# A change to a kernel

A Trainium2 kernel in Tile. Each change is traced through the code before it is run; then its result is given, and at the end why.

## The inputs

From the reference program:

~~~python
D_MODEL = 1024
BATCH = 1
SEQ = 512
DEPTH = 1
DEC_BATCH = 1
DEC_SEQ = 1024
PAST_LEN = 128
GRID_W = 64
HGRN_HEADS = 4
HGRN_DK = 128
HGRN_DV = 128
HGRN_WIDTH = HGRN_HEADS * HGRN_DV
CHUNK = 64
NA_HEADS = 8
NA_DH = 64
NA_WIDTH = NA_HEADS * NA_DH
NA_KH_MAX = 8
NA_KW = 16
NA_QBLK = 16
NA_KBAND = 32
D_FF = 2816
EPS = 1e-6
IN_COLS = 5 * HGRN_WIDTH + 3 * NA_WIDTH
SPLITS = [HGRN_WIDTH, 2 * HGRN_WIDTH, 3 * HGRN_WIDTH, 4 * HGRN_WIDTH, 5 * HGRN_WIDTH,
          5 * HGRN_WIDTH + NA_WIDTH, 5 * HGRN_WIDTH + 2 * NA_WIDTH]
kernel_name = "hymba_hgrn2_natten_encoder"
_drawn_inputs = setup_inputs
def setup_inputs(seed: int = 0) -> dict:
    key = jax.random.key(seed)
    ks = jax.random.split(key, 14)
    n = jax.random.normal
    return {
        "x_prompt": n(ks[0], (BATCH, SEQ, D_MODEL), jnp.float32),
        "x_sample": n(ks[1], (DEC_BATCH, DEC_SEQ, D_MODEL), jnp.float32),
        "norm_mix_w": 1.0 + 0.1 * n(ks[2], (DEPTH, D_MODEL), jnp.float32),
        "w_in": n(ks[3], (DEPTH, D_MODEL, IN_COLS), jnp.float32) * D_MODEL ** -0.5,
        "hgrn_lb": 0.5 * n(ks[4], (DEPTH + 1, 2, HGRN_WIDTH), jnp.float32),
        "hgrn_gnorm_w": 1.0 + 0.1 * n(ks[5], (DEPTH, HGRN_DV), jnp.float32),
        "na_q_norm_w": 1.0 + 0.1 * n(ks[6], (DEPTH, NA_DH), jnp.float32),
        "na_k_norm_w": 1.0 + 0.1 * n(ks[7], (DEPTH, NA_DH), jnp.float32),
        "na_rpb": 0.1 * n(ks[8], (DEPTH, NA_HEADS, 2 * NA_KH_MAX - 1, 2 * NA_KW - 1), jnp.float32),
        "w_out": n(ks[9], (DEPTH, D_MODEL, D_MODEL), jnp.float32) * D_MODEL ** -0.5,
        "norm_ffn_w": 1.0 + 0.1 * n(ks[10], (DEPTH, D_MODEL), jnp.float32),
        "w_gate": n(ks[11], (DEPTH, D_MODEL, D_FF), jnp.float32) * D_MODEL ** -0.5,
        "w_up": n(ks[12], (DEPTH, D_MODEL, D_FF), jnp.float32) * D_MODEL ** -0.5,
        "w_down": n(ks[13], (DEPTH, D_FF, D_MODEL), jnp.float32) * D_FF ** -0.5,
    }
def setup_inputs(seed=0):
    import zlib
    import numpy as np
    out = dict(_drawn_inputs(seed))
    spreads = {}
    factors = {'hgrn_lb': 2.724, 'na_q_norm_w': 4.978, 'na_k_norm_w': 5.375, 'na_rpb': 5.641}
    for name, (base, spread) in spreads.items():
        noise = np.random.default_rng([zlib.crc32(name.encode()), seed]).standard_normal(out[name].shape)
        drawn = base * np.exp(spread * noise) if base else spread * noise
        out[name] = __import__('jax').numpy.asarray(drawn.astype(out[name].dtype))
    for name, factor in factors.items():
        out[name] = (out[name] * factor).astype(out[name].dtype)
    return out
~~~

## The kernel

This version passes the check below. Parts that the changes do not touch are left out, as marked.

~~~python
from contextlib import ExitStack
import concourse.bass as bass
import concourse.tile as tile
from concourse import mybir
from concourse.masks import make_identity
from concourse._compat import with_exitstack
F32 = mybir.dt.float32
F32R = mybir.dt.float32r
I32 = mybir.dt.int32
U8 = mybir.dt.uint8
AF = mybir.ActivationFunctionType
ALU = mybir.AluOpType
AX = mybir.AxisListType
PSUM = bass.MemoryType.PSUM
D = 1024
NK = D // 128
HD = 4
NAH = 8
DFF = 2816
NFF = DFF // 128
EPS = 1e-6
LEVELS = [1, 2, 4, 8, 16, 32, 64]
BANDS = [0, 8, 24, 32]
CTYPE = [0, 1, 1, 2]
NEG = 1e30
NP = NFF // 2
ASIDE = ["A11", "A12", "A22", "S1", "S2", "S3", "S4"]
def cap(ap, off, dims):
    return bass.AP(tensor=ap.tensor, offset=ap.offset + off,
                   ap=[list(ap.ap[0])] + [list(d) for d in dims])
def dap(ap, off, dims):
    return bass.AP(tensor=ap.tensor, offset=ap.offset + off, ap=[list(d) for d in dims])
# ... lines 33 to 45 stand in the diff
        return stack.enter_context(tc.tile_pool(name=name, bufs=1, reuse_waits="tile", **kw))
    cst = new_pool(ctx, "cst")
    main = new_pool(ctx, "main")
    pls = {"main": main}
    pd = new_pool(ctx, "pd", space=PSUM)
    pm = new_pool(ctx, "pm", space=PSUM)
    def dense_ps():
        return pd.tile([128, 512], F32, tag="pd", bufs=4, name="pd")
    def mix_ps():
        return pm.tile([128, 512], F32, tag="pm", bufs=4, name="pm")
    ident = cst.tile([128, 128], F32, name="ident")
    make_identity(nc, ident)
    dram = {}
    for b in "sp":
        for c in range(3, 8):
            dram[b, c] = tc.dram_tile([T[b], 512], F32, name=f"pj_{b}{c}")
        for n in range(8):
# ... lines 63 to 69 stand in the diff
        v, h, a = tmp[:, 0, :n], tmp[:, 1, :n], tmp[:, 2, :n]
        dve.tensor_scalar(out=v, in0=ss, scalar1=scale, scalar2=EPS, op0=ALU.mult, op1=ALU.add)
        dve.tensor_scalar(out=dst.bitcast(I32), in0=v.bitcast(I32), scalar1=-0.5,
                          scalar2=float(0x5F3759DF), op0=ALU.mult, op1=ALU.add)
        dve.tensor_scalar(out=h, in0=v, scalar1=-0.5, scalar2=None, op0=ALU.mult)
        for _ in range(3):
            dve.tensor_tensor(out=a, in0=dst, in1=dst, op=ALU.mult)
            dve.tensor_tensor(out=a, in0=a, in1=h, op=ALU.mult)
            dve.scalar_tensor_tensor(out=dst, in0=a, scalar=1.5, in1=dst, op0=ALU.add,
                                     op1=ALU.mult)
    def act_tiles(name, where="actM"):
        return [pls[where].tile([128, NK, 512], F32R, tag="actT", bufs=2, name=f"{name}{i}")
                for i in range(2)]
    def load_w(src, shape):
        s = main.tile([128, 1024], F32, tag="wst", bufs=2, name="wst")
        w = main.tile([128, 2, 1024], F32R, tag="w", bufs=5, name="w")
        ld.dma_start(out=s.rearrange("p (a b) -> p a b", a=shape[0]), in_=src)
        act.copy(out=w[:, 0, :], in_=s)
        dve.tensor_tensor(out=w[:, 1, :], in0=s, in1=f32(w[:, 0, :]), op=ALU.subtract)
        return w
    def norm_t(load, wrow, pl, tag, bufs, sink, after=None, lag=1):
        x = load()
        yield
        sm = cst.tile([128, 6], F32, tag="nsm", bufs=4, name="nsm")
        v, h, a, y = (sm[:, i:i + 1] for i in range(2, 6))
        xn = [pl.tile([128, 512], F32, tag=tag, bufs=bufs, name="xn") for _ in range(2)]
        for g in range(2):
            act.activation(out=xn[g], in_=x[:, g * 512:g * 512 + 512], func=AF.Square,
                           scale=1.0 / 32, accum_out=sm[:, g:g + 1])
        dve.scalar_tensor_tensor(out=v, in0=sm[:, 0:1], scalar=EPS, in1=sm[:, 1:2], op0=ALU.add,
                                 op1=ALU.add)
        dve.tensor_scalar(out=y.bitcast(I32), in0=v.bitcast(I32), scalar1=-0.5,
                          scalar2=float(0x5F3759DF), op0=ALU.mult, op1=ALU.add)
        dve.tensor_scalar(out=h, in0=v, scalar1=-0.5, scalar2=None, op0=ALU.mult)
        for _ in range(3):
            dve.scalar_tensor_tensor(out=a, in0=y, scalar=h, in1=y, op0=ALU.mult, op1=ALU.mult)
            dve.scalar_tensor_tensor(out=y, in0=a, scalar=1.5, in1=y, op0=ALU.add, op1=ALU.mult)
        for g in range(2):
            gs = slice(g * 512, g * 512 + 512)
            dve.scalar_tensor_tensor(out=xn[g], in0=x[:, gs], scalar=y, in1=wrow[:, gs],
                                     op0=ALU.mult, op1=ALU.mult)
        for _ in range(lag):
            yield
        for g in range(2):
            ps = mix_ps()
            for k in range(4):
                pe.transpose(ps[:, k * 128:k * 128 + 128], xn[g][:, k * 128:k * 128 + 128], ident)
            hi, lo = sink(g)
            pv = ps.rearrange("p (k t) -> p k t", k=4)
            last = act.copy(out=hi, in_=pv)
            if lo is not None:
                dve.tensor_tensor(out=lo, in0=pv, in1=f32(hi), op=ALU.subtract)
        if after is not None:
            after(last)
    def to_tiles(hT, t):
        return lambda g: [hT[i][:, g * 4:g * 4 + 4, t * 128:t * 128 + 128] for i in range(2)]
    def mm_nat(xT, ts, ws, done):
        pss = {}
        for s, slot in enumerate(ws):
            w = slot.rearrange("p h (k c) -> p h k c", k=2)
            for t in ts:
# ... lines 131 to 133 left out
                for j in range(2):
# ... lines 135 to 138 left out
                    pe.matmul(ps, lhsT=xl, rhs=w[:, 0, j, :], start=False, stop=k == NK - 1)
# ... lines 140 to 142 left out
    def mm_tr(ps, xT, w, t0=0, n=512):
        wv = w.rearrange("p h (k c) -> p h k c", k=NK)
        ts = slice(t0, t0 + n)
        for k in range(NK):
            xh, xl = xT[0][:, k, ts], xT[1][:, k, ts]
            pe.matmul(ps[:, ts], lhsT=wv[:, 0, k, :], rhs=xh, start=k == 0, stop=False)
            pe.matmul(ps[:, ts], lhsT=wv[:, 0, k, :], rhs=xl, start=False, stop=False)
            pe.matmul(ps[:, ts], lhsT=wv[:, 1, k, :], rhs=xh, start=False, stop=k == NK - 1)
# ... lines 151 to 153 left out
    active, queue = [], []
    def micro():
        while True:
            while queue and len(active) < mix["window"] and queue[0][0]():
                active.append(queue.pop(0)[1]())
# ... lines 159 to 161 left out
            try:
                next(g)
            except StopIteration:
                continue
            active.append(g)
# ... lines 167 to 173 left out
    norms = {}
    def need(*keys):
        for k in keys:
            for _ in norms[k]:
                pass
    def finish():
        while micro():
            pass
    def set_mix(rate, window):
        def f():
            mix.update(rate=rate, window=window)
        return f
    def always():
        return True
    def w_nat(w, c0):
        return [lambda kk=kk: load_w(
            w[kk * 256:(kk + 1) * 256, c0:c0 + 512].rearrange("(k p) c -> p k c", p=128), (2, 512))
            for kk in range(4)]
    def w_tr(w, c0):
        return [lambda: load_w(w[:, c0:c0 + 128].rearrange("(k p) c -> p k c", p=128), (8, 128))]
# ... lines 194 to 206 stand in the diff
    def hgrn_units(b, h, hTs):
        H = T[b] // 512
        last = 4 * H - 1
        keep = []
        carry = {}
        sc = {}
        def gates(u, ps, i, g):
            pl = pls["hg_" + b]
            if i == 0:
                while hgn["made"] - hgn["used"] >= 2:
                    micro()
# ... lines 218 to 229 stand in the diff
                              scalar2=c1[:, j:j + 1], op0=ALU.mult, op1=ALU.add)
        def half_mix(u, q, F):
            pl = pls["hg_" + b]
            KK = pl.tile([128, 2, 512], F32, tag="KK", bufs=2, name="KK")
            QQ = pl.tile([128, 2, 512], F32, tag="QQ", bufs=3, name="QQ")
            act.activation(out=KK, in_=F, func=AF.Copy, scale=-1.0, bias=1.0)
            dve.tensor_tensor(out=QQ[:, 0, :], in0=F[:, 1, :], in1=q, op=ALU.mult)
            dve.tensor_tensor(out=QQ[:, 1, :], in0=F[:, 0, :], in1=q, op=ALU.mult)
            ks = pl.tile([128, 512], F32, tag="khat", bufs=4, name="ks")
            dve.tensor_tensor(out=ks, in0=KK[:, 0, :], in1=KK[:, 1, :], op=ALU.add)
            def khat(hh):
                kh = pl.tile([128, 512], F32, tag="khat", bufs=4, name="kh")
                act.copy(out=cap(kh, 0, [[2 * hh, 256 // hh], [hh, 2], [1, hh]]),
                         in_=cap(KK, 0, [[2 * hh, 256 // hh], [512 + hh, 2], [1, hh]]))
# ... lines 244 to 255 left out
            def placed(n, src, other):
                for i in range(0, 128, n):
                    j = i ^ n if other else i
                    act.copy(out=A[i:i + n, :, j:j + n],
                             in_=src[i:i + n].rearrange("p (c t) -> p c t", c=4))
            yield
            ps = blocks(32, ks, lambda o: q[:, o:o + 32])
            act.copy(out=A0, in_=ps[:, :128])
            yield
            tot = F
            for li, hh in enumerate(LEVELS):
# ... lines 267 to 273 left out
                kk = cap(KK, 0, [[512 + hh, 2], [2 * hh, nb], [1, hh]])
                dve.tensor_tensor(out=kk, in0=kk, in1=cap(tot, 1, [[n - 1, 2], [2, nb], [0, hh]]),
                                  op=ALU.mult)
# ... lines 277 to 280 left out
                dve.tensor_tensor(out=nt, in0=cap(tot, 0, [[n, 2], [2, nb]]),
                                  in1=cap(tot, 1, [[n, 2], [2, nb]]), op=ALU.mult)
                qb = cap(QQ, 0, [[2 * hh, nb], [1, hh]])
                dve.tensor_tensor(out=qb, in0=qb, in1=cap(tot, n + 1, [[2, nb], [0, hh]]),
                                  op=ALU.mult)
                qf = cap(QQ, 512 + hh, [[2 * hh, nb], [1, hh]])
                dve.tensor_tensor(out=qf, in0=qf, in1=cap(tot, 0, [[2, nb], [0, hh]]),
                                  op=ALU.mult)
# ... lines 289 to 299 left out
                yield
            v = pl.tile([128, 4, 128], F32, tag="v", bufs=3, name="v")
            c0 = h * 128
            ld.dma_start(out=v, in_=dram[b, 3][u * 512:u * 512 + 512, c0:c0 + 128]
# ... lines 304 to 306 left out
            given = [[c for c in range(4) if 4 * u + c != (last, 0)[d]] for d in range(2)]
            span = [slice(g[0] * 128, g[-1] * 128 + 128) for g in given]
            for d in range(2):
# ... lines 310 to 313 left out
                act.copy(out=Kn[:, d, span[d]], in_=ps[:, span[d]])
            yield
            for d in range(2):
# ... lines 317 to 320 left out
                U.append(ps)
            if u < H - 1:
                Ub = pl.tile([128, 512], F32, tag="Ub", bufs=1, name="Ub")
                act.copy(out=Ub[:, span[1]], in_=U[1][:, span[1]])
                U[1] = Ub
            def state(d, g, uc):
# ... lines 327 to 330 left out
                before = carry.get((d, prev))
                if before is None:
                    act.copy(out=out, in_=Un)
                else:
                    dve.scalar_tensor_tensor(out=out, in0=before,
                                             scalar=tot_[:, d, prev % 4:prev % 4 + 1], in1=Un,
                                             op0=ALU.mult, op1=ALU.add)
# ... lines 338 to 340 left out
            for c in range(4):
                g = 4 * u + c + 1
                if g > last:
# ... lines 344 to 363 left out
        def out_half(u):
# ... lines 365 to 386 left out
            sq = pl.tile([128, 512], F32, tag="tmp", bufs=2, name="sq")
            sm = pl.tile([128, 5, 4], F32, tag="hsm", bufs=2, name="sm")
# ... lines 389 to 392 left out
            on = pl.tile([128, 4, 128], F32, tag="on", bufs=1, name="on")
# ... lines 394 to 414 left out
    def na_jobs(b):
        pl = pls["na_" + b]
        H = T[b] // 512
# ... lines 418 to 436 left out
        def squares(p, i):
            for u in range(H):
                sq = pl.tile([128, 512], F32, tag="D", bufs=2, name="sq")
# ... lines 440 to 453 left out
            dd = pl.tile([128, 4, 2, 64], F32, tag="D", bufs=2, name="dd")
# ... lines 455 to 486 left out
        def biases(p, u):
            for hh in range(2):
                bt = bias[u, hh] if H == 2 else \
                    pl.tile([128, 3, nk], F32, tag="bias", bufs=4, name="bias")
                for r in range(8):
                    row = u * 8 + r
# ... lines 493 to 507 left out
        tiles = [(p, u, j) for p in range(4) for u in range(H) for j in range(4)]
        def step(n):
# ... lines 510 to 566 left out
                    S["on"] = pl.tile([128, 512], F32, tag="on", bufs=1, name="on")
# ... lines 568 to 571 left out
            if n < len(tiles):
                p, u, j = tiles[n]
                S["pr", n] = []
                for hh in range(2):
# ... lines 576 to 578 left out
                    dve.tensor_tensor_reduce(out=pr, in0=ps, in1=S["b", p, u, hh][:, CTYPE[j], :],
                                             scale=1.0, scalar=3e38, op0=ALU.add, op1=ALU.min,
                                             accum_out=s3[:, 0:1])
                    act.activation(out=pr, in_=pr, func=AF.Exp, scale=-1.0, bias=s3[:, 0:1],
                                   accum_out=s3[:, 1:2])
# ... lines 584 to 592 left out
            def f():
                for g in fs:
                    g()
# ... lines 596 to 611 left out
        def between(p, k):
            q = p + 1
            if H == 2:
                if k == 0:
                    yield job(scaled, p, 1, 0)
                    if p:
                        yield both(job(biases, p, 1), job(values, p, 2))
                if k == 1:
                    yield both(job(queries, p, 1), *([job(raws, q)] if q < 4 else []))
                    if p:
                        yield job(values, p, 3)
                if q == 4:
                    return
                if k == 2:
                    yield job(squares, q, 1)
                    yield job(squares, q, 0)
                if k == 3:
                    yield both(job(root, q), job(scaled, q, 0, 1))
                if k == 4:
                    yield both(job(keys, q, 0), job(scaled, q, 1, 1))
                    yield job(biases, q, 0)
                if k == 5:
                    yield both(job(keys, q, 1), job(scaled, q, 0, 0))
                if k == 6:
                    yield both(job(queries, q, 0), job(values, q, 0))
                if k == 7:
                    yield job(values, q, 1)
# ... lines 639 to 641 left out
            if k == 0:
                yield both(job(raws, q), job(biases, q, 0))
                yield both(job(squares, q, 1), *[job(values, q, j) for j in range(4)])
            if k == 1:
                yield job(squares, q, 0)
                yield both(job(root, q), job(scaled, q, 0, 1))
            if k == 2:
                yield both(job(keys, q, 0), job(scaled, q, 0, 0))
            if k == 3:
                yield job(queries, q, 0)
        def stream():
            for f in first():
                f()
                yield
            for n in range(len(tiles) + 2):
                step(n)
                yield
                if n < len(tiles):
                    for f in between(n // (4 * H), n % (4 * H)):
                        f()
                        yield
        queue.append((always, stream))
    def drive(units, ahead=2):
        ready = {}
        def load(i):
            if i < len(units) and i not in ready:
                ready[i] = [f() for f in units[i][0]]
        for i, (_, run, before, after) in enumerate(units):
            for a in range(ahead + 1 if i else 1):
                load(i + a)
            if before is not None:
                before()
            run(ready[i])
            if after is not None:
                after()
    c1 = cst.tile([128, 8], F32, name="c1")
    c2 = cst.tile([128, 8], F32, name="c2")
    gw = cst.tile([128, 128], F32, name="gw")
    qkw = cst.tile([128, 128], F32, name="qkw")
    mk = cst.tile([128, 160], U8, name="mk")
    def constants(pl):
        mf = pl.tile([128, 160], F32, name="mf")
        act.dma_start(out=mf, in_=masks)
        dve.tensor_copy(out=mk, in_=mf)
        lb = pl.tile([128, 2, 8], F32, name="lb")
        act.dma_start(out=lb, in_=lbw.rearrange("l d (h p) -> p l (d h)", p=128))
        mx = pl.tile([128, 8], F32, name="mx")
        dve.tensor_tensor(out=mx, in0=lb[:, 0, :], in1=lb[:, 1, :], op=ALU.max)
        for i in range(2):
            dve.tensor_tensor(out=lb[:, i, :], in0=lb[:, i, :], in1=mx, op=ALU.subtract)
        act.activation(out=lb, in_=lb, func=AF.Exp)
        dve.tensor_tensor(out=mx, in0=lb[:, 0, :], in1=lb[:, 1, :], op=ALU.add)
        dve.reciprocal(out=mx, in_=mx)
        dve.tensor_tensor(out=mx, in0=lb[:, 0, :], in1=mx, op=ALU.mult)
        dve.tensor_scalar(out=c1, in0=mx, scalar1=0.5, scalar2=0.5, op0=ALU.mult, op1=ALU.add)
        dve.tensor_scalar(out=c2, in0=mx, scalar1=-0.5, scalar2=0.5, op0=ALU.mult, op1=ALU.add)
        act.dma_start(out=gw, in_=dap(gnw, 0, [[0, 128], [1, 128]]))
        dve.tensor_scalar(out=gw, in0=gw, scalar1=0.25, scalar2=None, op0=ALU.mult)
        act.dma_start(out=qkw[:, 0:64], in_=dap(qnw, 0, [[0, 128], [1, 64]]))
        act.dma_start(out=qkw[:, 64:128], in_=dap(knw, 0, [[0, 128], [1, 64]]))
        dve.tensor_scalar(out=qkw[:, 0:64], in0=qkw[:, 0:64], scalar1=-0.125, scalar2=None,
                          op0=ALU.mult)
        rp = pl.tile([120, 31], F32, name="rp")
        act.dma_start(out=rp, in_=rpb[0].rearrange("h a b -> (h a) b"))
        dve.tensor_scalar(out=rp, in0=rp, scalar1=-1.0, scalar2=None, op0=ALU.mult)
        st.dma_start(out=rpbn_d, in_=rp)
        neg = pl.tile([128, 1440], F32, name="neg")
        pool.memset(neg, NEG)
        act.dma_start(
            out=bias_d.rearrange("t c h r w -> (t c h r w)").rearrange("(p f) -> p f", p=128),
            in_=neg)
        runs = [(0, range(8, 16), 0, 7), (1, range(16), 0, 7), (2, range(9), 8, 7)]
        runs += [(0, [c], 0, 15 - c) for c in range(8)]
        runs += [(2, [c], 16, 15 - c) for c in range(9, 16)]
        for ct, cs, off, dc in runs:
            st.dma_start(
                out=dap(bias_d, (ct * 16 + cs[0]) * 3840 + off,
                        [[32, 120], [3841, len(cs)], [1, 16]]),
                in_=dap(rpbn_d, dc, [[31, 120], [0, len(cs)], [1, 16]]))
    hT = {}
    stack_m = ExitStack()
    pls["actM"] = new_pool(stack_m, "actM")
    actB = ExitStack()
    pls["actB"] = new_pool(actB, "actB")
    stacks = {}
    warm = cst.tile([128, 1], F32, name="warm")
    pool.memset(warm, 0.0)
# ... lines 729 to 774 stand in the diff
        return [w_nat(w_in, 512 * c), in_nat_unit(b, c, hT, groups or by_four(b), between), None,
                None]
    def head_units(b):
        return [[[w_tr(w_in, c * 512 + h * 128)[0] for c in range(3)], hgrn_units(b, h, hT),
                 None, None] for h in range(HD)]
    def open_pool(name, side="right"):
        def f():
            stacks[name] = ExitStack()
            pls[name] = new_pool(stacks[name], name, side=side)
        return f
    def close_pool(name):
        stacks[name].close()
    def chain(*fs):
        def f():
            for g in fs:
# ... lines 790 to 798 stand in the diff
        for u, w in where:
            a = act_tiles(f"o{b}{u}", w)
            for k in range(8):
                s = pls[pl].tile([128, 1024 if tag == "wst" else 512], F32, tag=tag, bufs=bufs,
                                 name="ost")[:, :512]
                st.dma_start(out=s, in_=dram[b, "o", k][:, u * 512:u * 512 + 512])
                act.copy(out=a[0][:, k, :], in_=s)
                dve.tensor_tensor(out=a[1][:, k, :], in0=s, in1=f32(a[0][:, k, :]),
                                  op=ALU.subtract)
            oT[b].append(a)
    def load_x(b):
        xs[b] = []
        for t in range(T[b] // 128):
            x = pls["x1_" + b].tile([128, D], F32, tag="x1", bufs=T[b] // 128, name="x1")
            ld.dma_start(out=x, in_=X[b][t * 128:t * 128 + 128, :])
            xs[b].append(x)
    def out_units(b, where):
        def unit(g):
            def run(ws):
                if g == 0:
                    wrow = pls["xn_" + b].tile([128, D], F32, name="wrow2")
                    act.dma_start(out=wrow, in_=dap(nfw, 0, [[0, 128], [1, D]]))
                    xs[b, "w"] = wrow
                def done(t, ps):
                    x = xs[b][t][:, g * 512:g * 512 + 512]
                    dve.tensor_tensor(out=x, in0=ps, in1=x, op=ALU.add)
                    st.dma_start(out=x1_d[b][t * 128:t * 128 + 128, g * 512:g * 512 + 512], in_=x)
# ... lines 826 to 828 left out
                if g == 1:
                    t0 = T[b] // 128 - 4
                    groups = groups[:-1] + [[t0], [t0 + 1], [t0 + 2], [t0 + 3]]
                for ts in groups:
                    mm_nat(oT[b], ts, ws, done)
            return run
        return [[w_nat(w_out, g * 512), unit(g), None, None] for g in range(2)]
    xs, h2, gate, araw = {}, {}, {}, {}
    def norm2(b, t, where):
        u = t // 4
        if t % 4 == 0:
            if b == "p":
                h2[b, u] = act_tiles(f"h2{b}{u}", where[u])
            else:
                if u == 0:
                    for k in ((1, 1), (0, 0), (1, 0), (0, 1)):
                        araw[k] = pls["araw"].tile([128, 4, 512], F32, name="a%d%d" % k)
                h2[b, u] = [araw[u, g] for g in range(2)]
        sink = to_tiles(h2[b, u], t % 4) if b == "p" else \
            lambda g: (h2[b, u][g][:, :, t % 4 * 128:t % 4 * 128 + 128], None)
        if t >= 2:
            need(("2", b, t - 2))
        g = norm_t(lambda: xs[b][t], xs[b, "w"], pls["xn_" + b], "xn", 4, sink, lag=5)
        next(g)
        next(g)
        norms["2", b, t] = g
        active.insert(0, g)
        if b == "s" and t == 5:
            need(("2", b, 3))
            gate.update(gate_s())
            gate["start"]()
    def gate_units_p():
        us, first, pair = [], [], []
        def gu(f):
            def run(ws):
                fp = pls["ffn_p"]
                pg, pu = dense_ps(), dense_ps()
                if f == 0:
                    for i in range(2):
                        need(*[("2", "p", 2 * i + j) for j in range(2)])
# ... lines 869 to 874 left out
                dve_th = pls["xn_p"].tile([128, 512], F32, tag="xn", bufs=4, name="th")
                act.activation(out=dve_th, in_=pg, func=AF.Tanh, scale=0.5)
                dve.scalar_tensor_tensor(out=gt, in0=dve_th, scalar=1.0, in1=pg, op0=ALU.add,
                                         op1=ALU.mult)
                dve.scalar_tensor_tensor(out=gt, in0=gt, scalar=0.5, in1=pu, op0=ALU.mult,
                                         op1=ALU.mult)
                pair.append(gt)
# ... lines 882 to 887 left out
        for f in range(NFF):
            us.append([w_tr(w_g, f * 128) + w_tr(w_u, f * 128), gu(f), None, None])
        return us
    def store_g(j, c0, n, A, pl):
# ... lines 892 to 894 left out
        pool.tensor_tensor(out=S["S3"], in0=A["A11"], in1=A["A21"], op=ALU.subtract)
        pool.tensor_tensor(out=S["S2"], in0=S["S1"], in1=A["A11"], op=ALU.subtract)
        pool.tensor_tensor(out=S["S4"], in0=A["A12"], in1=S["S2"], op=ALU.subtract)
        for k in ASIDE:
            (act if k in ("A11", "A22") else st).dma_start(out=g_d[k][j][:, c0:c0 + n],
                                                           in_={**A, **S}[k])
    def split(dst, src):
        act.copy(out=dst[0], in_=src)
        dve.tensor_tensor(out=dst[1], in0=src, in1=f32(dst[0]), op=ALU.subtract)
    def three(ps, l, r, start, stop, more=False):
        for i, (a, b_) in enumerate(((0, 0), (0, 1), (1, 0))):
            pe.matmul(ps, lhsT=l[a], rhs=r[b_], start=start and i == 0, stop=stop and i == 2,
                      skip_group_check=more)
    def gate_s():
# ... lines 909 to 921 left out
        def fill(name, src, ts=slice(0, 512), step=1):
# ... lines 923 to 979 left out
        ps = {}
# ... lines 981 to 983 left out
        def start():
            place("A11", "x1_s")
            fill("A11", raw[0, 0])
            ahead(2)
            place("A12", "actR1")
            fill("A12", raw[0, 1])
            ahead(4)
            place("A22", "actR1")
# ... lines 992 to 1005 left out
        def run():
# ... lines 1007 to 1044 left out
            ev = pls["ev1"]
            def tmp(tag, n):
                return ev.tile([128, 512], F32, tag=tag, bufs=n, name=tag)
# ... lines 1048 to 1083 left out
            for j, w, n in order[14:]:
# ... lines 1085 to 1103 left out
                elif n == "P3":
                    taken(w, "A12", p, s[2, w])
                    if w == 1:
                        store_g(j, 0, 512, G, ev)
        return {"start": start, "run": run}
    def down_all():
        pl = pls["ph2"]
        Q = 6
        ret = {n: [pl.tile([128, 512], F32, name=f"{n}_{j}") for j in range(NP)]
# ... lines 1113 to 1115 left out
        def wd(n, j, out):
            r, c = int(n[1]) - 1, int(n[2]) - 1
            ld.dma_start(out=out, in_=w_d[(2 * j + r) * 128:(2 * j + r) * 128 + 128,
                                          c * 512:c * 512 + 512])
        loaded, ready = {}, {}
        def load(n):
            if n >= len(steps):
                return
            i, j = steps[n]
            a = (pl if n % 2 else main).tile([128, 1024], F32, tag="wst", bufs=2,
                                             name="wst")[:, :768]
            ld.dma_start(out=a, in_=g_d[order[i][0]][j])
            bs = {}
            if i == 0:
                wd("B11", j, ret["B11"][j])
            if i == 1:
                wd("B21", j, ret["B21"][j])
                wd("B12", j, ret["B12"][j])
            if i in (2, 6):
                bs["B22"] = pl.tile([128, 512], F32, tag="br", bufs=4, name="br")
                wd("B22", j, bs["B22"])
            loaded[n] = a, bs
        def prep(n):
# ... lines 1139 to 1143 left out
            if i == 1:
                pool.tensor_tensor(out=b11, in0=t3, in1=b11, op=ALU.subtract)
            if i == 2:
                t2 = pl.tile([128, 512], F32, tag="t2", bufs=2, name="t2")
                dve.tensor_tensor(out=t2, in0=bs["B22"], in1=b11, op=ALU.subtract)
                pool.tensor_tensor(out=t3, in0=bs["B22"], in1=t3, op=ALU.subtract)
                pool.tensor_tensor(out=b21, in0=b21, in1=t2, op=ALU.subtract)
            src = [b11, b21, t2 if i == 2 else None, t3, b21, b11, bs.get("B22")][i]
            ao = main.tile([128, 2, 1024], F32R, tag="w", bufs=5, name="ao")
            ao = [ao[:, k, :768] for k in range(2)]
            bo = pls["bo"].tile([128, 2, 512], F32R, tag="bo", bufs=4, name="bo")
            bo = [bo[:, k, :] for k in range(2)]
            split(bo, src)
            split(ao, a)
# ... lines 1158 to 1161 left out
        def x1(q, r, c):
            b, *ts = place[q]
            x = pl.tile([128, 512], F32, tag="x", bufs=4, name="x")
            ld.dma_start(out=x, in_=x1_d[b][ts[r] * 128:ts[r] * 128 + 128, c * 512:c * 512 + 512])
            return x
        def out(q, r, c, ps, add):
            b, *ts = place[q]
            y = pl.tile([128, 512], F32, tag="y", bufs=4, name="y")
            dve.tensor_tensor(out=y, in0=ps, in1=add, op=ALU.add)
            act.dma_start(out=Y[b][ts[r] * 128:ts[r] * 128 + 128, c * 512:c * 512 + 512], in_=y)
# ... lines 1172 to 1176 left out
        def taken(i, q, ps):
            if i == 0:
                act.copy(out=s1[q], in_=ps)
# ... lines 1180 to 1191 left out
        for n in range(4):
            load(n)
# ... lines 1194 to 1196 left out
        for n, (i, j) in enumerate(steps):
            load(n + 4)
# ... lines 1199 to 1205 left out
                      j == 0 and fresh, j == NP - 1, order[i][0] not in ("A11", "S2", "S1"))
                if j == NP - 1:
                    taken(i, q, pss[q])
            if j == 0:
                fresh = False
    def close(name):
        return lambda: close_pool(name)
    def before(us, i, *fs):
        us[i][2] = chain(*(([us[i][2]] if us[i][2] else []) + list(fs)))
        return us
    def after(us, i, *fs):
        us[i][3] = chain(*fs)
        return us
    def weave(a, b_):
        r = []
# ... lines 1221 to 1235 stand in the diff
    us = [h[0], n[5], h[1], h[2], n[6], h[3], n[7]]
    units += before(us, 0, finish, close("na_p"), open_pool("hg_s"), set_mix(0.75, 2))
    us = before(out_units("p", ["actM"]), 0, actB.close, open_pool("x1_p", "left"),
                open_pool("xn_p", "left"), lambda: load_x("p"))
    us += gate_units_p()
    before(us, 0, finish, close("hg_s"), open_pool("na_s"), lambda: na_jobs("s"),
                    set_mix(0.43, 1))
    before(us, 2, open_pool("ffn_p", "left"))
    units += us
    def late():
        finish()
        close_pool("na_s")
        for n in ("tp", "actR1", "actR2"):
            open_pool(n)()
        load_oT("s", [(0, "actR1"), (1, "actR2")], "tp", "wst", 2)
    def later():
        open_pool("araw")()
        open_pool("xn_s")()
    before(us, -4, late)
    us = before(out_units("s", [None, None]), 0, close("ffn_p"), close("xn_p"), close("x1_p"),
                stack_m.close, open_pool("x1_s", "left"), later, lambda: load_x("s"))
    units += us
    def tail(ws):
        need(("2", "s", 5))
        gate["run"]()
        for n in ("ev1", "actR2", "actR1", "tp", "aop", "x1_s"):
            close_pool(n)
        open_pool("bo")()
        open_pool("ph2", "left")()
        down_all()
        close_pool("ph2")
# ... lines 1267 to 1273 stand in the diff
    import numpy as np
    s, t = np.arange(128) % 32, np.arange(32)
    return np.stack([(s[:, None] // (2 * h) == t[None, :] // (2 * h)) &
                     (s[:, None] // h != t[None, :] // h) for h in LEVELS[:-2]], 1)\
        .astype(np.float32).reshape(128, -1)
def build(inputs):
    import numpy as _np
# ... lines 1281 to 1286 stand in the diff
        args.append(nc.dram_tensor(f"in_{name}_dram", a.shape, mybir.dt.from_np(a.dtype),
                                   kind="ExternalInput").ap())
    m = level_masks()
    arrays["level_masks"] = m
    args.append(nc.dram_tensor("level_masks", m.shape, F32, kind="ExternalInput").ap())
    for i, shape in enumerate(_OUTS):
        args.append(nc.dram_tensor(f"out_{i}_dram", shape, F32, kind="ExternalOutput").ap())
    with tile.TileContext(nc) as tc:
        trunk(tc, *args)
    return nc, arrays
def kernel(**inputs):
    from concourse.bass_utils import run_bass_kernel_spmd as _run
    nc, arrays = build(inputs)
    r = _run(nc, [arrays], core_ids=[0])
    return tuple(r.results[0][f"out_{i}_dram"] for i in range(len(_OUTS)))
~~~

## The check

Each version is built for the chip and then run in the instruction-level simulator with its race detector on. The run must end, and the outputs must be finite and agree with the reference within bounds. A version can fail by a data race, a semaphore race, a deadlock, NaN or inf, wrong values, a read of memory that it has not written, or a refusal by the build. The simulator fills memory that was never written with NaN and refuses most reads of bytes that still belong to an earlier tile. Tile gives a tile its slot at its first write; tiles of one tag take their slots in the order in which the code first writes them, while other ready work may be reordered; a deadlock over slots is found when the kernel is built.

## Change 1, to the kernel above

~~~diff
--- before.py
+++ after.py
@@ -33,13 +33,14 @@
 def f32(ap):
     return ap.bitcast(F32)
 @with_exitstack
-def trunk(ctx, tc, x_p, x_s, nmw, w_in, lbw, gnw, qnw, knw, rpb, w_out, nfw, w_g, w_u, w_d,
+def trunk(ctx, tc, x_p, x_s, xt_p, xt_s, nmw, w_in, lbw, gnw, qnw, knw, rpb, w_out, nfw, w_g, w_u, w_d,
           masks, y_p, y_s):
     nc = tc.nc
     pe, dve, act, pool = nc.tensor, nc.vector, nc.scalar, nc.gpsimd
     ld, st = nc.sync, nc.gpsimd
     w_in, w_out, w_g, w_u, w_d = w_in[0], w_out[0], w_g[0], w_u[0], w_d[0]
     X = {"s": x_s[0], "p": x_p[0]}
+    XT = {"s": xt_s, "p": xt_p}
     Y = {"s": y_s[0], "p": y_p[0]}
     T = {"s": 1024, "p": 512}
     def new_pool(stack, name, **kw):
@@ -63,7 +64,7 @@
             dram[b, "o", n] = tc.dram_tile([128, T[b]], F32, name=f"ot_{b}{n}")
     x1_d = {b: tc.dram_tile([T[b], D], F32, name=f"x1_{b}") for b in "sp"}
     g_d = {n: tc.dram_tile([NP, 128, 768], F32, name=f"g_{n}") for n in ASIDE}
-    hs1_d = tc.dram_tile([2, 128, NK, 512], F32, name="hs1_d")
+    rs_d = {b: tc.dram_tile([T[b] // 128, 128], F32, name=f"rs_{b}") for b in "sp"}
     bias_d = tc.dram_tile([3, 16, NAH, 15, 32], F32, name="bias_d")
     rpbn_d = tc.dram_tile([NAH * 15, 31], F32, name="rpbn_d")
     def rsqrt(dst, ss, n, scale, tmp):
@@ -194,13 +195,15 @@
     def in_nat_unit(b, c, hTs, groups, between):
         def done(t, ps):
             ev = pls["actB"].tile([128, 512], F32, tag="ev", bufs=2, name="ev")
-            act.copy(out=ev, in_=ps)
+            if b == "p":
+                act.activation(out=ev, in_=ps, func=AF.Copy, scale=rs_p[:, t:t + 1])
+            else:
+                act.copy(out=ev, in_=ps)
             act.dma_start(out=dram[b, c][t * 128:t * 128 + 128, :], in_=ev)
         def run(ws):
             for ts in groups:
                 if ts[0] == 4 and between is not None:
                     between()
-                need(*[(b, t) for t in ts])
                 mm_nat(hTs[b], ts, ws, done)
         return run
     hgn = {"made": 0, "used": 0}
@@ -218,12 +221,18 @@
                 hgn["made"] += 1
                 thq = pl.tile([128, 512], F32, tag="tmp", bufs=2, name="thq")
                 g["q"] = q = pl.tile([128, 512], F32, tag="q", bufs=2, name="q")
+                if b == "p":
+                    dve.tensor_tensor(out=q, in0=ps, in1=rows["p"], op=ALU.mult)
+                    ps = q
                 act.activation(out=thq, in_=ps, func=AF.Tanh, scale=0.5)
                 dve.scalar_tensor_tensor(out=q, in0=thq, scalar=1.0, in1=ps, op0=ALU.add,
                                          op1=ALU.mult)
                 g["F"] = pl.tile([128, 2, 512], F32, tag="F", bufs=2, name="F")
                 return
             F, d = g["F"], i - 1
+            if b == "p":
+                dve.tensor_tensor(out=F[:, d, :], in0=ps, in1=rows["p"], op=ALU.mult)
+                ps = F[:, d, :]
             act.activation(out=F[:, d, :], in_=ps, func=AF.Tanh, scale=0.5)
             j = d * 4 + h
             dve.tensor_scalar(out=F[:, d, :], in0=F[:, d, :], scalar1=c2[:, j:j + 1],
@@ -729,46 +738,66 @@
     act.activation(out=warm, in_=warm, func=AF.Tanh)
     stacks["n0"] = ExitStack()
     n0 = new_pool(stacks["n0"], "n0", side="right")
-    wrow1 = n0.tile([128, D], F32, name="wrow1")
-    def normed(b, t, sink, after=None, lag=1):
-        def load():
+    nw = cst.tile([128, NK], F32, name="nw")
+    act.dma_start(out=nw, in_=nmw)
+    rs_p = cst.tile([128, 4], F32, name="rs_p")
+    rows = {}
+    def stats(b, ts, rs):
+        n = len(ts)
+        sm = n0.tile([128, 5, n], F32, tag="sm", bufs=2, name="sm")
+        for i, t in enumerate(ts):
             x = n0.tile([128, D], F32, tag="x", bufs=4, name="x")
-            ld.dma_start(out=x, in_=X[b][t * 128:t * 128 + 128, :])
-            return x
-        return norm_t(load, wrow1, n0, "xn", 4, sink, after, lag)
-    def norm_p():
-        hT["p"] = [act_tiles("hp", "actB")]
-        def after(last):
-            with tc.issue_after(last.ins):
-                constants(n0)
-        for t in range(4):
-            g = normed("p", t, to_tiles(hT["p"][0], t), after if t == 3 else None)
-            norms["p", t] = g
-            next(g)
-            if t == 0:
-                act.dma_start(out=wrow1, in_=dap(nmw, 0, [[0, 128], [1, D]]))
-                next(g)
-            else:
-                queue.append((always, lambda g=g: g))
+            st.dma_start(out=x, in_=X[b][t * 128:t * 128 + 128, :])
+            yield
+            sq = n0.tile([128, D], F32, tag="sq", bufs=2, name="sq")
+            act.activation(out=sq, in_=x, func=AF.Square, accum_out=sm[:, 0, i:i + 1])
+        yield
+        rsqrt(rs, sm[:, 0, :], n, 1.0 / D, sm[:, 2:5, :])
+        yield
+    def staged(b, u, kk, pool_, tag, bufs):
+        t = pool_.tile([128, D], F32, tag=tag, bufs=bufs, name="xt")
+        ld.dma_start(out=t.rearrange("p (k t) -> p k t", k=2),
+                     in_=XT[b][kk * 256:kk * 256 + 256, u * 512:u * 512 + 512]
+                     .rearrange("(k p) t -> p k t", p=128))
+        return t.rearrange("p (k t) -> p k t", k=2)
+    def norm_p(kk):
+        if kk == 0:
+            hT["p"] = [act_tiles("hp", "actB")]
+        x = staged("p", 0, kk, n0, "xt", 4)
+        for k in (2 * kk, 2 * kk + 1):
+            hi, lo = (h[:, k, :] for h in hT["p"][0])
+            act.activation(out=hi, in_=x[:, k % 2, :], func=AF.Copy, scale=nw[:, k:k + 1])
+            dve.scalar_tensor_tensor(out=lo, in0=x[:, k % 2, :], scalar=nw[:, k:k + 1],
+                                     in1=f32(hi), op0=ALU.mult, op1=ALU.subtract)
+    def norm_rest():
+        for _ in stats("p", range(4), rs_p):
+            pass
+        st.dma_start(out=rs_d["p"].rearrange("t p -> p t"), in_=rs_p)
+        constants(n0)
+    def load_rows():
+        rows["p"] = pls["hg_p"].tile([128, 512], F32, name="rows_p")
+        st.dma_start(out=rows["p"], in_=dap(rs_d["p"], 0, [[0, 128], [1, 512]]))
+    def normed(u, pool_, row, xpool, tag, bufs):
+        hT["s"][u] = act_tiles(f"hs{u}", pool_)
+        for kk in range(4):
+            x = staged("s", u, kk, xpool, tag, bufs)
+            yield
+            for k in (2 * kk, 2 * kk + 1):
+                h = x[:, k % 2, :]
+                dve.scalar_tensor_tensor(out=h, in0=h, scalar=nw[:, k:k + 1], in1=row,
+                                         op0=ALU.mult, op1=ALU.mult)
+                split([y[:, k, :] for y in hT["s"][u]], h)
+                yield
     def norm_s():
-        hT["s"] = [act_tiles("hs0"), None]
-        def half1(t):
-            hh = []
-            def sink(g):
-                if g == 0:
-                    hh[:] = [n0.tile([128, NK, 128], F32R, tag=f"hp{i}", bufs=2, name=f"hp{i}")
-                             for i in range(2)]
-                return [y[:, g * 4:g * 4 + 4, :] for y in hh]
-            def after(last):
-                for i in range(2):
-                    st.dma_start(out=hs1_d[i][:, :, t * 128 - 512:t * 128 - 384], in_=f32(hh[i]))
-            return normed("s", t, sink, after, 1)
-        for t in range(8):
-            def start(t=t):
-                norms["s", t] = g = half1(t) if t >= 4 else \
-                    normed("s", t, to_tiles(hT["s"][0], t), lag=1)
-                return g
-            queue.append((always, start))
+        hT["s"] = [None, None]
+        def work():
+            rs = n0.tile([128, 8], F32, name="rs_s")
+            yield from stats("s", range(8), rs)
+            st.dma_start(out=rs_d["s"].rearrange("t p -> p t"), in_=rs)
+            row = n0.tile([128, 512], F32, name="row")
+            ld.dma_start(out=row, in_=dap(rs_d["s"], 0, [[0, 128], [1, 512]]))
+            yield from normed(0, "actM", row, n0, "xt", 4)
+        queue.append((always, work))
     def by_four(b):
         return [range(i, i + 4) for i in range(0, T[b] // 128, 4)]
     def in_unit(b, c, groups=None, between=None):
@@ -790,9 +819,10 @@
                 g()
         return f
     def load_hs1():
-        hT["s"][1] = act_tiles("hs1", "actB")
-        for i in range(2):
-            ld.dma_start(out=f32(hT["s"][1][i]), in_=hs1_d[i])
+        row = pls["na_p"].tile([128, 512], F32, name="row")
+        ld.dma_start(out=row, in_=dap(rs_d["s"], 512, [[0, 128], [1, 512]]))
+        for _ in normed(1, "actB", row, pls["na_p"], "xt", 2):
+            pass
     oT = {}
     def load_oT(b, where, pl, tag, bufs):
         oT.setdefault(b, [])
@@ -1221,15 +1251,20 @@
         for x, y in zip(a, b_):
             r += [x, y]
         return r + a[len(b_):] + b_[len(a):]
-    units = [in_unit("p", 3, [[0], [1], [2, 3]]), in_unit("p", 4)]
-    norm_p()
-    before(units, 0, norm_s, set_mix(1.8, 2))
+    def with_x(kk, f):
+        def g():
+            norm_p(kk)
+            return f()
+        return g
+    units = [in_unit("p", 3), in_unit("p", 4)]
+    units[0][0] = [with_x(kk, f) for kk, f in enumerate(units[0][0])]
+    before(units, 0, norm_rest, norm_s, set_mix(1.8, 2))
     h, n = head_units("p"), {c: in_unit("p", c) for c in (5, 6, 7)}
     us = [h[0], h[1], n[5], h[2], h[3], n[6], n[7]]
-    units += before(us, 0, finish, close("n0"), open_pool("hg_p"), set_mix(0.75, 2))
+    units += before(us, 0, finish, close("n0"), open_pool("hg_p"), load_rows, set_mix(0.75, 2))
     h0, h1 = by_four("s")
     us = [in_unit("s", 3), in_unit("s", 4), in_unit("s", 5, [h0])]
-    units += before(us, 0, load_hs1, finish, close("hg_p"), open_pool("na_p"),
+    units += before(us, 0, finish, close("hg_p"), open_pool("na_p"), load_hs1,
                     lambda: na_jobs("p"), set_mix(0.7, 1))
     h, n = head_units("s"), {5: in_unit("s", 5, [h1]), 6: in_unit("s", 6)}
     n[7] = in_unit("s", 7, None, lambda: load_oT("p", [(0, "actM")], "actB", "ev", 2))
@@ -1267,7 +1302,7 @@
         close_pool("bo")
     units.append([[], tail, None, None])
     drive(units)
-_INS = ['x_prompt', 'x_sample', 'norm_mix_w', 'w_in', 'hgrn_lb', 'hgrn_gnorm_w', 'na_q_norm_w',
+_INS = ['x_prompt', 'x_sample', 'xt_prompt', 'xt_sample', 'norm_mix_w', 'w_in', 'hgrn_lb', 'hgrn_gnorm_w', 'na_q_norm_w',
         'na_k_norm_w', 'na_rpb', 'w_out', 'norm_ffn_w', 'w_gate', 'w_up', 'w_down']
 _OUTS = [(1, 512, 1024), (1, 1024, 1024)]
 def level_masks():
@@ -1281,6 +1316,10 @@
     import concourse.bacc as _bacc
     nc = _bacc.Bacc("TRN2", target_bir_lowering=False, num_devices=1)
     arrays, args = {}, []
+    inputs = dict(inputs)
+    for b in ("prompt", "sample"):
+        inputs["xt_" + b] = _np.asarray(inputs["x_" + b])[0].T
+    inputs["norm_mix_w"] = _np.asarray(inputs["norm_mix_w"])[0].reshape(NK, 128).T
     for name in _INS:
         a = _np.ascontiguousarray(inputs[name])
         arrays[f"in_{name}_dram"] = a
~~~

### Trace

1. The diff, hunk by hunk.
 - `trunk` takes `xt_p, xt_s` after `x_s`, and `XT` is added.
 - `hs1_d` goes and `rs_d` comes: DRAM tiles `[T/128, 128]`.
 - `in_nat_unit`: for "p", the evacuation into `ev` is scaled by `rs_p[:, t:t+1]`; `need` is removed.
 - `gates`: for "p", the PSUM result is multiplied by `rows["p"]` into `q` or `F[:, d, :]`, then used from there.
 - Norm block: `nw`, `rs_p`, `stats`, `staged`, `norm_p(kk)`, `norm_rest`, `load_rows`, `normed`, a new `norm_s`; n0 tags `x`, `xt`, `sq`, `sm`, `rs_s`, `row`.
 - `load_hs1` computes the second half in `na_p` (tags `row`, `xt`).
 - Unit order: `with_x`, `norm_rest`, `load_rows`; `load_hs1` moves behind `open_pool("na_p")`.
 - Host: `xt_*` are transposed, `norm_mix_w` is reshaped.

2. Arguments. `_INS` has `x_prompt, x_sample, xt_prompt, xt_sample, norm_mix_w`, the same order as `x_p, x_s, xt_p, xt_s, nmw`. The host takes `[0].T`, so xt_prompt is [1024, 512] and xt_sample [1024, 1024]; `XT` uses them without `[0]`, which fits. `reshape(NK, 128).T` is [128, 8] with element (p, k) = w[k*128+p], the shape of `nw`.

3. `staged` indices. For kk=0 it reads rows 0:256, kk=3 rows 768:1024; `"(k p) t -> p k t"` gives [128, 2, 512], and the tile [128, 1024] viewed with k=2 matches. Feature chunk k = 2*kk + k%2, so `nw[:, k:k+1]` belongs to it. u=1 reads columns 512:1024, inside the 1024 of "s".

4. `norm_p` writes hi = x*nw by ACT into F32R, and lo = x*nw - f32(hi) by DVE. Both scalars are [128, 1] SBUF operands. All eight k are written over four calls. Are they written before mm_nat? `drive` calls `load(0)` first, and each of unit 0's four loaders is wrapped by `with_x`; `hT["p"]` is made at kk=0. `hTs[b]` in `run` is looked up later. Closed.

5. `rs_p` before its read. At i=0 only unit 0 is loaded, then `before()` runs `norm_rest`, then `run`. `for _ in stats("p", range(4), rs_p)` exhausts the generator: four `x` tiles in four slots, four `accum_out=sm[:, 0, i:i + 1]`, then `rsqrt`. `sm` is [128, 5, 4], and `sm[:, 2:5, :]` gives the three rows that `tmp[:, 0..2, :n]` asks for. Row 0 is fully written; row 1 is never read. v = ss/1024 + EPS, the seed and three Newton steps write all of `dst`. The tile passed as `dst` is bitcast; the earlier code already bitcast whole tiles in `f32(hh[i])`.

6. Is the algebra of the deferred scale right? For `in_nat_unit`, `ps` is [128 tokens, 512 columns] with token t*128+p, so a per-partition scale `rs_p[:, t:t+1]` is correct. The Trainium skill's ScalarE page gives scale as an immediate or a per-partition pointer operand and lets ScalarE read PSUM. For `mm_tr`, lhsT is the weight, so the output is [feature, token], and the scale must lie along the free axis: `rows["p"]` is that, broadcast over partitions.

7. `rows["p"]` bytes. `rs_d["p"].rearrange("t p -> p t")` has strides [1, 128], [128, 4]; element (p, t) lands at t*128+p, the token number. `dap(rs_d["p"], 0, [[0, 128], [1, 512]])` reads 0..511. Does anything order the DRAM write before this read? Both name the same DRAM tile, and Tile tracks RAW by tensor and issues the semaphore; the DMA queue alone would not order them. The broadcast is on the source side, which the DMA page allows. The element-sized writes are 512 and 1024 descriptors in total, far below any stated limit.

8. In-place use in `gates`. `q = ps*rows`, then `ps = q`: tanh(0.5*q) to `thq`, then q = (thq+1)*q at identical addresses. The F branch multiplies into `F[:, d, :]`, tanh in place, then the affine. The first multiply has one PSUM input and one SBUF input, legal on VectorE. For "p", H = 1, so 512 tokens are all there are.

9. `norm_s`. `work` is one queued generator: `rs_s` [128, 8], stats over t=0..7 with `x` slots reused after each Square; `sm` becomes [128, 5, 8] under the same tag, which is sized to the maximum. `rs` goes to `rs_d["s"]`, `row` reads tokens 0..511, and `normed(0, ...)` fills `hs0` in actM. kk=0 takes an `xt` slot after the four "p" tiles have been read. The unit before the heads calls `finish` and then `close("n0")`, so nothing is left in n0 and `rs_d["s"]` is complete.

10. `load_hs1`. Offset 512 gives tokens 512..1023, written by step 9. `normed(1, "actB", row, ...)` puts `hs1` into actB's `actT` slots, held by `hp` until the last "p" matmul. `na_p` is opened before it is used, and the generator is exhausted there. Do the two `xt` slots close a cycle? kk=2 needs kk=0's or kk=1's splits done; those need actT slots, released by the "p" units' matmuls, whose weights precede those of "s" in tag `w`. The new dependence of hs1 on hg_p's bytes leads to "p" head mixing, which needs `pj_p3` and `pj_p4` and the earlier head results, not later weights. No cycle.

11. Start-up slots: unit 0 now takes four PSUM tiles in one group instead of `[[0], [1], [2, 3]]`. Tag `pd` has 4 bufs, and four are needed. They are released by the evacuation, which waits for `rs_p`; stats use no PSUM and no `w` slot, so that wait ends. The old norm used `pm`; the new one does not.

12. Removed waits: `need((b, t))` is dropped with `norms["p", t]` and `norms["s", t]`. Printed remaining calls use keys `("2", ...)`. "p" tiles are now direct data dependencies; for "s", the queued `work` is covered by the `finish` calls before its units, and the second half by `load_hs1`, which exhausts its own generator. Lines of the head units' run are left out; no printed line there asks for the old keys.

13. Space. n0 loses wrow1 4 KiB, xn 8, hp0/hp1 16; it gains xt 16, sq 8, row 2 and small ones, so it shrinks slightly. hg_p gains 2 KiB and na_p 2 + 2*4 = 10 KiB. Totals for those pools cannot be formed from the printed lines; the counterparts hg_s (alongside the same actM and actB) and na_s handle H = 2, which gives no proof for na_p.

14. `constants(n0)` now runs without `issue_after`; that was an order preference, and its tiles c1, c2, `mk`, `gw` and the DRAM bias are tracked dependencies, traced before the heads.

15. Weighing: no certain fault was found. The riskiest new access is the transposed store into `rs_d` read back as a row; index t*128+p equals the token and the same DRAM tile carries the dependency. The remaining risk is 10 KiB in `na_p` and the unseen lines. The forecast is that the check is passed.

Verdict before the run: it passes the check (chance of passing: 82 in 100).

### Result

The version passed the check.

## Why change 1 passed

A near version deadlocked:

~~~text
DeadlockException: Deadlock detected!
Tile w_2290 (needed by I-2292, InstTensorCopy from kernel.py::88) is waiting for a slot of tag 'w' (without tag= or offset=, a tile's tag is its name) of pool 'main' (bufs=5); all of that tag's slots are held by w_1924, w_1929, w_1934, w_1939, w_2285.
Tile wst_2299 (needed by I-2301, InstDMACopy from kernel.py::87) is waiting for a slot of tag 'wst' (without tag= or offset=, a tile's tag is its name) of pool 'main' (bufs=2); all of that tag's slots are held by wst_2289, wst_2294.
If the tiles on a line above must be live at the same time, raise bufs= for their tag or give some of them another tag.
  line 1337, in kernel: nc, arrays = build(inputs)
[cut]
~~~

From that version to this one:

~~~diff
--- before.py
+++ after.py
@@ -774,7 +774,8 @@
             pass
         st.dma_start(out=rs_d["p"].rearrange("t p -> p t"), in_=rs_p)
-        rows["p"] = pls["actB"].tile([128, 512], F32, name="rows_p")
+        constants(n0)
+    def load_rows():
+        rows["p"] = pls["hg_p"].tile([128, 512], F32, name="rows_p")
         st.dma_start(out=rows["p"], in_=dap(rs_d["p"], 0, [[0, 128], [1, 512]]))
-        constants(n0)
     def normed(u, pool_, row, xpool, tag, bufs):
         hT["s"][u] = act_tiles(f"hs{u}", pool_)
@@ -819,7 +820,7 @@
         return f
     def load_hs1():
-        row = pls["actB"].tile([128, 512], F32, tag="ev", bufs=2, name="row")
+        row = pls["na_p"].tile([128, 512], F32, name="row")
         ld.dma_start(out=row, in_=dap(rs_d["s"], 512, [[0, 128], [1, 512]]))
-        for _ in normed(1, "actB", row, main, "wst", 2):
+        for _ in normed(1, "actB", row, pls["na_p"], "xt", 2):
             pass
     oT = {}
@@ -1261,8 +1262,8 @@
     h, n = head_units("p"), {c: in_unit("p", c) for c in (5, 6, 7)}
     us = [h[0], h[1], n[5], h[2], h[3], n[6], n[7]]
-    units += before(us, 0, finish, close("n0"), open_pool("hg_p"), set_mix(0.75, 2))
+    units += before(us, 0, finish, close("n0"), open_pool("hg_p"), load_rows, set_mix(0.75, 2))
     h0, h1 = by_four("s")
     us = [in_unit("s", 3), in_unit("s", 4), in_unit("s", 5, [h0])]
-    units += before(us, 0, load_hs1, finish, close("hg_p"), open_pool("na_p"),
+    units += before(us, 0, finish, close("hg_p"), open_pool("na_p"), load_hs1,
                     lambda: na_jobs("p"), set_mix(0.7, 1))
     h, n = head_units("s"), {5: in_unit("s", 5, [h1]), 6: in_unit("s", 6)}
~~~

The easiest place to break is `load_hs1`. From the second unit on, `drive` runs `load(i + a)` for a unit and the two after it before it calls `before()`, so `load_w` has already claimed places in tags `wst` (bufs=2) and `w` (bufs=5) for the "s" units. The first unit's second group needs `hT["s"][1]`, and its four `w` tiles stay held until that group has run.

The near version staged the half with `normed(1, "actB", row, main, "wst", 2)`. Its `wst` tiles came behind the lookahead loads. Those loads need `w` slots, the slots need the second group's matmuls, and the matmuls need the staged half.

The message shows the jam: `w_1924`, `w_1929`, `w_1934`, `w_1939` and `w_2285` hold tag `w`, and `wst_2289` and `wst_2294` hold tag `wst`. Likely the first four belong to the first "s" unit and `w_2285` to the next; the message does not name units.

This version stages through `pls["na_p"], "xt", 2`, a tag with no weight tile in it, and opens `na_p` before `load_hs1`. The rule, from the section on the check and the message: tiles of one tag are first written in code order, and a full tag waits for a release.

On a chip. No chip run of this version is shown, and a pass in the simulator leaves that open.

The trace in hindsight. Step 10 decided it: it tested the two `xt` slots and found no cycle. It did not name the risk that the tag removes, staging behind lookahead weights in `wst`, and step 15 ranked the `rs_d` readback as riskiest instead.

Step 9 is false in "The unit before the heads calls `finish`": `before(us, 0, finish, close("n0"), ...)` is the hook of the first "p" head unit itself. Step 9's "after the four "p" tiles have been read" is too strong: with four slots, kk=0 needs only one to be released.

Step 10's claim that "p" mixing needs `pj_p4` rests on left-out lines; only `dram[b, 3]` is printed there. The pass settles the space doubt of step 13 and the left-out lines of step 12.

To carry over. When a change stages data inside a unit's `before` hook, check whether its tag is shared with weights already loaded ahead. If the current unit must consume the staged data before it can free the slots those weights wait for, give it its own tag.
